# A change to a kernel

A Trainium2 kernel in Tile. Each change is traced through the code before it is run; then its result is given, and at the end why.

## The inputs

From the reference program:

~~~python
D_MODEL = 1024
BATCH = 1
SEQ = 256
DEPTH = 2
N_MIXERS = 2
N_ATTN_LAYERS = (DEPTH + 1) // 2
N_HGRN_LAYERS = DEPTH // 2
ATT_HEADS = 16
ATT_HEAD_DIM = 64
ATT_KV_HEADS = 2
Q_LORA_RANK = 256
IDX_HEADS = 8
IDX_DIM = 128
INDEX_TOPK = 256
Q_BLOCK = 128
ATT_KV_DIM = ATT_KV_HEADS * ATT_HEAD_DIM
ATT_IN_DIM = Q_LORA_RANK + 2 * ATT_KV_DIM + IDX_DIM + IDX_HEADS
HGRN_EXPAND = 128
HGRN_HEADS = D_MODEL // HGRN_EXPAND
HGRN_F_DIM = HGRN_HEADS * HGRN_EXPAND
HGRN_V_DIM = D_MODEL // HGRN_HEADS
HGRN_CHUNK = 64
HGRN_IN_DIM = 2 * HGRN_F_DIM + D_MODEL + D_MODEL
D_FF = -(-8 * D_MODEL // (3 * 256)) * 256
ROPE_THETA = 500000.0
ATT_ROT_DIM = ATT_HEAD_DIM // 4
IDX_ROT_DIM = IDX_DIM // 4
DEEPNORM_ALPHA = (2 * DEPTH) ** 0.25
DEEPNORM_BETA = (8 * DEPTH) ** -0.25
LN_EPS = 1e-5
RMS_EPS = 1e-6
DEPTH_2 = 1
CHUNK = 64
GLA_HEADS = 4
GLA_DK = 128
GLA_DV = 256
GLA_LOWRANK = 16
GLA_GATE_TEMP = 16.0
MLA_HEADS = 8
MLA_Q_LORA = 384
MLA_KV_LORA = 256
MLA_NOPE = 128
def setup_inputs(seed=0):
    out = dict(first_inputs(seed))
    for name, value in second_inputs(seed + 1).items():
        if name != "x":
            out[name + "_2"] = value
    return out
def setup_inputs(seed=0):
    import zlib
    import numpy as np
    out = dict(_drawn_inputs(seed))
    spreads = {}
    factors = {'att_g_cq': 7.5,
     'att_g_ik': 7.673,
     'att_b_ik': 8.0,
     'hgrn_g_norm': 7.647,
     'gla_norm_2': 27.536,
     'q_norm_2': 8.0,
     'kv_norm_2': 8.0,
     'b_gate_2': 8.0,
     'post_mix_norm_2': 3.307,
     'pre_ffn_norm_2': 3.423,
     'post_ffn_norm_2': 17.106,
     'b_a2_2': 3.976}
    for name, (base, spread) in spreads.items():
        noise = np.random.default_rng([zlib.crc32(name.encode()), seed]).standard_normal(out[name].shape)
        drawn = base * np.exp(spread * noise) if base else spread * noise
        out[name] = __import__('jax').numpy.asarray(drawn.astype(out[name].dtype))
    for name, factor in factors.items():
        out[name] = (out[name] * factor).astype(out[name].dtype)
    return out
~~~

## The kernel

This version passes the check below. Parts that the changes do not touch are left out, as marked.

~~~python
import contextlib
import math
import numpy as np
import concourse.bass as bass
from concourse import mybir
F32 = mybir.dt.float32
F32R = mybir.dt.float32r
BF16 = mybir.dt.bfloat16
I32 = mybir.dt.int32
U32 = mybir.dt.uint32
AF = mybir.ActivationFunctionType
ALU = mybir.AluOpType
AX = mybir.AxisListType
P = 128
D = 1024
DFF = 2816
ALPHA = 4.0 ** 0.25
LN_EPS = 1e-5
RMS_EPS = 1e-6
# ... lines 20 to 37 left out
def _consts():
# ... lines 39 to 47 left out
    for l in range(7):
# ... lines 49 to 51 left out
        lev.append(np.where(late, (r >= mid) & (r <= t), (r > t) & (r < mid)))
        if l:
            msk.append(((r % 64 // (2 * h) == t // (2 * h)) & ((r % (2 * h)) < h))[:, :64][:, late[0, :64]])
    lev.append(r <= t)
# ... lines 56 to 65 left out
    off, cols = {}, 0
    for k, v in c.items():
        off[k] = (cols, v.shape[1])
        cols += v.shape[1]
    return np.ascontiguousarray(np.concatenate(list(c.values()), 1).astype(np.float32)), off
CONSTS, OFF = _consts()
class Net:
    def __init__(self, tc, ins, consts, out, ctx):
        self.tc, self.nc, self.ins, self.consts, self.out = tc, tc.nc, ins, consts, out
        pool = lambda name, bufs, **kw: ctx.enter_context(tc.tile_pool(name=name, bufs=bufs, **kw))
        self.cp = pool("cp", 1)
        self.sb = {k: pool(k, n) for k, n in BUFS.items()}
        ps = bass.MemoryType.PSUM
# ... lines 79 to 91 stand in the diff
                    i, last[i.engine].name,
                    mybir.DependencyInfo(mybir.DependencyClass.NoSync, mybir.DependencyReason.DATA), reason="later",
                )
    def tile(self, tag, shape, dt, name):
        return self.sb[tag].tile(list(shape), dt, tag=tag, name=name)
    def w4(self, shape=(P, D), dt=F32, name="w4"):
        return self.tile("w4", shape, dt, name)
    def g4(self, shape=(P, D), dt=F32, name="g4"):
        return self.tile("g4", shape, dt, name)
    def w2(self, s, shape=(P, 512), dt=F32, name="w2"):
        return self.tile("w2a" if s == 0 else "w2b", shape, dt, name)
    def w1(self, s, shape=(P, 256), dt=F32, name="w1"):
        return self.tile("w1a" if s == 0 else "w1b", shape, dt, name)
    def sm(self, s, n=8, dt=F32, name="sm"):
        return self.tile("sma" if s == 0 else "smb", (P, n), dt, name)
    def xt(self, name="xt"):
        return self.tile("xt", (P, 8, P), F32R, name)
    def bank(self, tag, shape=(P, 512), name=None):
        tag = BANKS.get(tag, tag)
        return self.ps[tag].tile(list(shape), F32, tag=tag, name=name or tag)
    def const(self, key, rows=P):
        o, n = OFF[key]
        return self.consts[0:rows, o : o + n]
    def load(self, tile, src, queue=None):
# ... lines 116 to 124 left out
    def row(self, src, tile, queue=None):
        n = src.shape[0]
        return self.load(tile[:, :n], src[None, :].to_broadcast([P, n]), queue)
    def halves(self, hi, lo, src, eng=None):
        self.nc.scalar.activation(hi, src, AF.Copy)
        if eng is None:
            self.nc.vector.tensor_sub(lo, src, hi.bitcast(F32))
            return
        for i in range(0, src.shape[-1], PIECE):
            c = slice(i, min(i + PIECE, src.shape[-1]))
            eng.tensor_sub(lo[:, c], src[:, c], hi[:, c].bitcast(F32))
    def unit(self, view, src, n, key=None):
        raw = self.tile("raw", (P, 1024), F32, "raw")
        hi = self.tile("rhi", (P, 1024), F32R, "rhi")
        lo = self.tile("rlo", (P, 1024), F32R, "rlo")
        self.nc.sync.dma_start(view(raw), src)
        self.halves(hi[:, :n], lo[:, :n], raw[:, :n], self.nc.gpsimd if key in ON_POOL else None)
        return hi, lo
    def group(self, w, c0, cn, K, key=None, k=0):
        KT = K // P
        step = max(1, 1024 // cn)
        res = []
        for k0 in range(k, KT, step):
            kt = min(step, KT - k0)
            hi, lo = self.unit(
                lambda raw: raw[:, : kt * cn].rearrange("p (k n) -> p k n", k=kt),
                w[k0 * P : (k0 + kt) * P, c0 : c0 + cn].rearrange("(k p) n -> p k n", p=P),
                kt * cn, key,
            )
# ... lines 154 to 159 stand in the diff
        mm(out, xh, wl, start=False, stop=False)
        mm(out, xl, wh, start=False, stop=stop)
    def proj(self, out, X, grp, sl=slice(None)):
        n = len(grp)
        for i, (k, wh, wl) in enumerate(grp):
            self.mm3(out, X[0][:, k, :], X[1][:, k, :], wh[:, sl], wl[:, sl], i == 0, i == n - 1)
    def copy(self, out, in_, site):
        if site in ON_ACT:
            self.nc.scalar.activation(out, in_, AF.Copy)
        else:
            self.nc.vector.tensor_copy(out, in_)
    def scaled(self, out, in_, scale, site):
        if site in ON_ACT:
            self.nc.scalar.activation(out, in_, AF.Copy, scale=scale)
        else:
            self.nc.vector.tensor_scalar(out, in_, scale, None, ALU.mult)
    def blocksT(self, blocks, tag="t"):
        tp = self.bank(tag, (P, 4, P))
        for j, b in enumerate(blocks):
            self.nc.tensor.transpose(tp[:, j, :], b, self.ident)
        return tp[:, : len(blocks), :]
    def cols(self, src, a, n):
        return [src[:, (a + j) * P : (a + j + 1) * P] for j in range(n)]
    def splitT(self, src, hi, lo, nb, tag="t"):
        for a in range(0, nb, 4):
            m = min(4, nb - a)
            self.halves(hi[:, a : a + m, :], lo[:, a : a + m, :], self.blocksT(self.cols(src, a, m), tag))
    def newT(self, src, tag="t"):
# ... lines 188 to 193 stand in the diff
        return r
    def rstd(self, s, src, n, eps):
        self.nc.vector.tensor_scalar(src, src, eps, None, ALU.add)
        return self.root(s, src, n)
    def meanvar(self, s, views):
        st = self.sm(s, 12, name="st")
        for i, v in enumerate(views):
            self.nc.vector.bn_stats(st[:, 6 * i : 6 * i + 6], v)
        mv = self.sm(s, 2, name="mv")
        self.nc.vector.bn_aggr(mv, st[:, : 6 * len(views)])
        return mv
    def meansq(self, src, dst, junk, n):
        self.nc.scalar.activation(junk[:, : src.shape[-1]], src, AF.Square, scale=n ** -0.5, accum_out=dst)
    def ln_residual(self, t, ys, g, b):
        nc, X = self.nc, self.X[t]
        for n in range(2):
            h = X[:, n * 512 : (n + 1) * 512]
            nc.vector.scalar_tensor_tensor(h, h, ALPHA, ys[n], ALU.mult, ALU.add)
        mv = self.meanvar(t, [X[:, 0:512], X[:, 512:1024]])
        r = self.rstd(t, mv[:, 1:2], 1, LN_EPS)
        for n in range(2):
            c = slice(n * 512, (n + 1) * 512)
            nc.vector.scalar_tensor_tensor(X[:, c], X[:, c], mv[:, 0:1], g[:, c], ALU.subtract, ALU.mult)
            nc.vector.scalar_tensor_tensor(X[:, c], X[:, c], r, b[:, c], ALU.mult, ALU.add)
    def ln_rows(self, l, i):
        return [self.row(self.ins[k][l, i], self.w4(name=k)) for k in ("ln_g", "ln_b")]
    def norm_heads(self, s, o, heads, d, dst):
        nc = self.nc
        sq = self.w2(s, (P, heads, d), name="sq")
        nc.scalar.activation(sq, o, AF.Square, scale=d ** -0.5)
        ss = self.sm(s, heads, name="ss")
        nc.vector.tensor_reduce(ss, sq, AX.X, ALU.add)
        r = self.rstd(s, ss, heads, RMS_EPS)
        nc.vector.tensor_tensor(
            dst.rearrange("p (h d) -> p h d", h=heads), o, r[:, :heads, None].to_broadcast([P, heads, d]), ALU.mult
        )
    def tables(self, s, o, n, eng):
        nc = self.nc
        pf = self.sm(s, 2, name="pos")
# ... lines 233 to 236 left out
        for t in range(2):
            eng.tensor_scalar(ang[:, t * n : (t + 1) * n], self.inv[:, o : o + n], pf[:, t : t + 1], None, ALU.mult)
        M = 12582912.0
        def rnd(dst, src, c):
            eng.tensor_scalar(dst, src, c, M, ALU.mult, ALU.add)
            eng.tensor_scalar(dst, dst, -M, None, ALU.add)
        def take(src, k, piece):
            if eng is nc.vector:
                eng.scalar_tensor_tensor(r, k, -piece, src, ALU.mult, ALU.add)
                return
            eng.tensor_scalar(tmp, k, piece, None, ALU.mult)
            eng.tensor_tensor(r, src, tmp, ALU.subtract)
        def pieces(value, bits, count):
            res = []
            for _ in range(count):
                e = math.floor(math.log2(value)) - bits + 1
                x = math.floor(value / 2.0 ** e) * 2.0 ** e
                res.append(x)
                value -= x
            return res
        big, small = pieces(math.pi * 4096, 6, 6), pieces(math.pi, 10, 4)
        rnd(k1, ang, 1.0 / (math.pi * 4096))
        src = ang
# ... lines 260 to 263 left out
        src = ang
# ... lines 265 to 269 left out
        eng.tensor_scalar(a, a, 2.0, None, ALU.mult)
        eng.tensor_tensor(a, a, k0, ALU.subtract)
        eng.tensor_tensor(a, a, a, ALU.mult)
        eng.tensor_scalar(a, a, -2.0, 1.0, ALU.mult, ALU.add)
        def finish():
            nc.scalar.activation(s, r, AF.Sin)
            nc.scalar.activation(tmp, r, AF.Sin, scale=0.5)
            eng.tensor_tensor(tmp, tmp, tmp, ALU.mult)
            eng.tensor_scalar(tmp, tmp, -2.0, 1.0, ALU.mult, ALU.add)
            three = lambda x: x.rearrange("p (t n) -> p t n", t=2)
            eng.tensor_tensor(self.cos[:, :, o : o + n], three(tmp), three(a), ALU.mult)
            eng.tensor_tensor(self.sin[:, :, 1, o : o + n], three(s), three(a), ALU.mult)
            eng.tensor_scalar(self.sin[:, :, 0, o : o + n], self.sin[:, :, 1, o : o + n], -1.0, None, ALU.mult)
        return finish
    def rope(self, t, x, heads, half, off, site):
# ... lines 285 to 288 left out
        new = self.w1 if n <= 256 else self.w2
        m1, m2 = (new(t, (P, n), name=k).rearrange("p (h s e) -> p h s e", h=heads, s=2) for k in ("m1", "m2"))
        c = self.cos[:, t, off : off + half]
        s = self.sin[:, t, :, off : off + half]
        e1, e2, e3 = (nc.gpsimd if site + k in ON_POOL else nc.vector for k in "abc")
        e1.tensor_tensor(m1, v, c[:, None, None, :].to_broadcast(sh), ALU.mult)
        e2.tensor_tensor(m2, v[:, :, ::-1, :], s[:, None, :, :].to_broadcast(sh), ALU.mult)
        e3.tensor_tensor(v, m1, m2, ALU.add)
    def setup(self):
# ... lines 298 to 306 stand in the diff
        self.cos = self.cp.tile([P, 2, n], F32, name="cos")
        self.sin = self.cp.tile([P, 2, 2, n], F32, name="sin")
        both = self.load(self.cp.tile([P, P + n], F32, name="ident"), self.consts[:, 0 : P + n], nc.scalar)
        self.ident, self.inv = both[:, :P], both[:, P:]
        self.posi = [self.cp.tile([P, 2], I32, name=f"pos{i}") for i in range(2)]
        for i, (pos, q) in enumerate(((ins["positions"], nc.scalar), (ins["positions_2"], nc.gpsimd))):
            self.load(self.posi[i], pos.rearrange("o (t p) -> p (o t)", p=P), q)
        self.nhalf = self.cp.tile([P, 8], F32, name="nhalf")
# ... lines 315 to 317 left out
        nc.scalar.activation(self.sm(0, 1, name="sin"), self.one, AF.Sin)
        self.negI = self.cp.tile([P, P], BF16, name="negI")
        nc.vector.tensor_scalar(self.negI, self.ident, NEG, None, ALU.mult)
    def turner(self, dst, src=None):
        def turn(t):
            dst[t] = self.newT(self.X[t] if src is None else src[t])
        return turn
    def dsa(self, dst):
        nc, ins = self.nc, self.ins
        w_in, w_uq, w_iq, w_o = (ins[k][0] for k in ("att_w_in", "att_w_uq", "att_w_iq", "att_w_o"))
        gv = self.row(ins["vec_a"], self.w4(name="vec_a"))
        gcq, gik, bik = gv[:, 0:256], gv[:, 256:384], gv[:, 384:512]
        cmask = self.load(self.w4((P, 256), name="cmask"), self.const("cmask"))
# ... lines 331 to 337 stand in the diff
            a = self.bank("dA%d" % t)
            self.proj(a[:, :384], XT[t], w["A"])
# ... lines 340 to 352 stand in the diff
            nc.vector.tensor_copy(kd[:, :, ::3, :], k[:, :, None, :].to_broadcast([P, 2, 2, 64]))
            tp = self.blocksT(self.cols(kd.rearrange("p g s d -> p (g s d)"), 0, 4), T[t])
            self.copy(kT[:, :, :, t * P : (t + 1) * P], tp.rearrange("p (g e) d -> p g e d", g=2), "d_kT")
        def inB(t):
# ... lines 357 to 363 stand in the diff
            nc.vector.tensor_scalar(wi[t], a[:, 256:264], 8 ** -0.5 * 128 ** -0.5, None, ALU.mult)
            ki = self.w1(t, (P, P), name="ki")
            nc.vector.scalar_tensor_tensor(ki, a[:, 128:256], mv[:, 0:1], gik, ALU.subtract, ALU.mult)
            nc.vector.scalar_tensor_tensor(ki, ki, r, bik, ALU.mult, ALU.add)
            self.rope(t, ki[:, None, :], 1, 16, 8, "rx%d" % t)
# ... lines 369 to 376 stand in the diff
        def score(t, n):
            nk = (t + 1) * P
            sc = keep[t][:, 128:384]
            prev = sc if n else cmask[:, 256 - nk :]
            per = 512 // nk
            qiT = self.w2(t, (P, 4, P), name="qiT")
            up(t, n, w["iq"], 1.0, 4, 16, 8, qiT, "ri")
            for h0 in range(0, 4, per):
                a = self.bank("dS%d" % t, (P, per, nk))
                for j in range(per):
                    nc.tensor.matmul(a[:, j, :], qiT[:, h0 + j, :], kiT[:, :nk], start=True, stop=True)
                rl = self.w2(t, (P, per, nk), name="rl")
# ... lines 389 to 392 left out
                for j in range(per):
                    h = 4 * n + h0 + j
                    nc.vector.scalar_tensor_tensor(
                        sc[:, :nk], rl[:, j, :], wi[t][:, h : h + 1], prev[:, :nk], ALU.mult, ALU.add
                    )
                    prev = sc
        def pick(t):
            nk = (t + 1) * P
# ... lines 401 to 403 left out
            for _ in range(8):
                m8 = self.sm(t, 8, name="m8")
                nc.vector.max(m8, src[:, :nk])
                nc.vector.match_replace(work[:, :nk], m8, src[:, :nk], -FMAX)
                src = work
            out = keep[t][:, 384:512].bitcast(BF16)
            nc.vector.tensor_tensor(out[:, :nk], work[:, :nk], sc[:, :nk], ALU.is_ge)
        def query(t, n):
            if n == 0:
                qT[t] = self.w4((P, 8, P), name="qT")
            up(t, n, w["uq"], 0.125, 8, 8, 0, qT[t][:, 4 * n : 4 * n + 4, :], "rq")
        def attend(t, g):
            nk = (t + 1) * P
            per = 512 // nk
# ... lines 418 to 446 stand in the diff
            elif key == "A2":
                w["A"] += self.group(w_in, 0, 384, D, "dsa_A2", 4)
# ... lines 449 to 455 stand in the diff
            if s == 0:
                w["r"] = self.tables(0, 0, 24, nc.vector)
            else:
# ... lines 459 to 478 stand in the diff
        p = self.w2(s, (P, per, nk), name="p")
        for j in range(per):
            nc.scalar.activation(p[:, j, :], L[:, j, :], AF.Exp, bias=nm[:, j : j + 1], accum_out=ss[:, j : j + 1])
# ... lines 482 to 490 stand in the diff
        at = [sum(CHUNKS[:i]) for i in range(len(CHUNKS))]
        last = len(CHUNKS) - 1
        groups, sil, hT = {}, {}, {}
        def group(key, ci, w, *args):
            if (key, ci) not in groups:
                groups[key, ci] = self.group(w, *args)
            return groups[key, ci]
        def first(ci, t):
            cn = CHUNKS[ci]
            a = self.bank("a")
            self.proj(a[:, :cn], HT[t], group("g", ci, wg, at[ci], cn, D))
            sil[ci, t] = self.w2(t, name="sil")
            nc.scalar.activation(sil[ci, t][:, :cn], a[:, :cn], AF.Silu)
        def second(ci, t):
            cn = CHUNKS[ci]
            a = self.bank("a")
            self.proj(a[:, :cn], HT[t], group("u", ci, wu, at[ci], cn, D))
            nc.vector.tensor_mul(sil[ci, t][:, :cn], a[:, :cn], sil[ci, t][:, :cn])
        def turned(ci, t):
            h = hT[ci, t] = (self.w2(t, (P, 4, P), F32R, name="hth"), self.w2(t, (P, 4, P), F32R, name="htl"))
            self.splitT(sil[ci, t], h[0], h[1], CHUNKS[ci] // P)
        def down(ci, t, part):
            cn = CHUNKS[ci]
            grp = group("d", ci, wd[at[ci] : at[ci] + cn, :], 0, 1024, cn)
            half = len(grp) // 2
            for k, wh, wl in grp if ci == last else grp[part * half : part * half + half]:
                for n in (part,) if ci == last else range(2):
                    c = slice(n * 512, (n + 1) * 512)
                    self.mm3(
                        Y[t][n], hT[ci, t][0][:, k, :], hT[ci, t][1][:, k, :], wh[:, c], wl[:, c],
# ... lines 521 to 527 stand in the diff
            middle = [m + x for m, x in zip(middle, ASIDE)]
        self.run(
            " ".join([(HEAD0, HEAD1, HEAD2)[i], *middle, (TAIL0, TAIL1, TAIL2)[i]]),
            {"g": first, "u": second, "h": turned, "d": down, "n": lambda t: finish(t, Y[t]), "z": turn, "x": beside},
        )
    def ffn_ln(self, i, HT, dst, aside=None, scale=None):
        ins = self.ins
        g, b = self.ln_rows(i, 1)
        def finish(t, y):
            self.ln_residual(t, y, g, b)
            if scale is not None:
                src[t] = self.rms_scaled(t, scale)
        src = None if scale is None else [None, None]
        turn = self.turner(dst, src)
        self.ffn(i, HT, ins["ffn_w_gate"][i], ins["ffn_w_up"][i], ins["ffn_w_down"][i], finish, turn, aside)
    def hgrn_bound(self):
        nc, ins = self.nc, self.ins
        lg = [self.w2(0, (8, P), name="lg") for _ in range(2)]
        for i in range(2):
            self.load(lg[i], ins["hgrn_lb_logits"][i].rearrange("(a b) -> a b", b=P))
        mx = self.w2(0, (8, P), name="mx")
# ... lines 549 to 559 left out
    def hgrn_consts(self):
        nc, ins, mx = self.nc, self.ins, self.bound
        stage = [self.w4(name="stage") for _ in range(3)]
        sel = self.load(stage[0][0:8, :], self.const("sel", 8)).rearrange("p (a b) -> p a b", a=8)
        lb = self.w4(name="lb")
        for n in range(2):
            tp = self.bank("t", (P, 4, P))
            for j in range(4):
                nc.tensor.matmul(tp[:, j, :], sel[:, n * 4 + j, :], mx, start=True, stop=True)
            c = slice(n * 512, (n + 1) * 512)
            self.copy(lb[:, c], tp.rearrange("p a b -> p (a b)"), "h_lb")
        lev = self.w4(dt=F32R, name="lev")
        nc.vector.tensor_copy(lev, self.load(stage[1], self.const("lev")))
        msk = self.w1(1, (P, 6, 32), mybir.dt.uint8, name="msk")
        o, n = OFF["msk"]
        both = self.load(stage[2][:, : n + P + 64], self.consts[:, o : o + n + P + 64])
# ... lines 576 to 582 left out
    def hgrn(self, XT, dst):
        nc, ins = self.nc, self.ins
        w_in, w_o = ins["hgrn_w_in"][0], ins["hgrn_w_o"][0]
        lb, lev, msk, suf, id64, gn = self.hgrn_held
        fg, q, v, sg, qT, kT, lf, dg = ([None, None] for _ in range(8))
        def evac(kind, t, n, a):
            c = slice(n * 512, (n + 1) * 512)
# ... lines 590 to 597 left out
            else:
                nc.scalar.activation(o, a, AF.Sigmoid)
                u = self.w2(t, name="u")
                nc.vector.scalar_tensor_tensor(u, o, 1.0, lb[:, c], ALU.subtract, ALU.mult)
                nc.vector.scalar_tensor_tensor(o, o, 2.0 ** -64, u, ALU.max, ALU.subtract)
        def logs(t):
            lf[t] = (self.tile("rhi", (P, D), F32R, "lfh"), self.tile("rlo", (P, D), F32R, "lfl"))
            for n in range(2):
                c = slice(n * 512, (n + 1) * 512)
                x = self.w2(t, name="lf")
                nc.scalar.activation(x, fg[t][:, c], AF.Ln)
                self.halves(lf[t][0][:, c], lf[t][1][:, c], x)
                nc.vector.tensor_scalar(fg[t][:, c], fg[t][:, c], -1.0, 1.0, ALU.mult, ALU.add)
        def turned(t):
            dg[t] = self.sm(t, 8, name="dg")
            qT[t], kT[t] = self.w4((P, 8, P), name="qT"), self.w4((P, 8, P), name="kT")
            for n in range(2):
                c, b = slice(n * 512, (n + 1) * 512), slice(4 * n, 4 * n + 4)
                qk = self.w2(t, (P, 4, P), name="qk")
                nc.gpsimd.tensor_tensor(qk.rearrange("p h d -> p (h d)"), q[t][:, c], fg[t][:, c], ALU.mult)
                nc.vector.tensor_reduce(dg[t][:, b], qk, AX.X, ALU.add)
                self.copy(qT[t][:, b, :], self.blocksT(self.cols(q[t], 4 * n, 4), "hT"), "h_qT")
                self.copy(kT[t][:, b, :], self.blocksT(self.cols(fg[t], 4 * n, 4), "hT"), "h_kT")
        S = [None]
        def state():
            S[0] = self.w4((P, 8, P), name="S")
            for n in range(2):
                c = slice(n * 512, (n + 1) * 512)
                a = self.bank("hE")
                nc.tensor.matmul(a, suf, lf[0][0][:, c], start=True, stop=False)
                nc.tensor.matmul(a, suf, lf[0][1][:, c], start=False, stop=True)
                e = self.w2(0, name="e")
                nc.scalar.activation(e, a, AF.Exp)
                nc.vector.tensor_mul(e, e, fg[0][:, c])
                a = self.bank("hS", (P, 4, P))
# ... lines 633 to 639 left out
        def pair(t, i):
            hs = slice(2 * i, 2 * i + 2)
# ... lines 642 to 645 left out
            eng.tensor_tensor(
                b, id64[:, None, :].to_broadcast([P, 2, 64]),
                dg[t][:, hs].rearrange("p (j o) -> p j o", o=1).to_broadcast([P, 2, 64]), ALU.mult,
            )
            for l0 in range(0, 7 + t, 2):
                m = min(2, 7 + t - l0)
                x = self.bank("hx%d" % (l0 // 2), (P, 2, 2, P), name="lx")
                rhs = lev[:, l0 * P : (l0 + m) * P].rearrange("p (l n) -> p l n", l=m)
                for j in range(2):
                    c = slice((2 * i + j) * P, (2 * i + j + 1) * P)
                    nc.tensor.matmul(x[:, j, :m, :], lf[t][0][:, c], rhs, start=True, stop=False)
                    nc.tensor.matmul(x[:, j, :m, :], lf[t][1][:, c], rhs, start=False, stop=True)
                e = self.w2(l0 // 2 % 2, (P, 2, 2, P), name="e")
                nc.scalar.activation(e[:, :, :m, :], x[:, :, :m, :], AF.Exp)
                for l in range(l0, l0 + m):
                    y = e[:, :, l - l0, :]
                    if l == 7:
                        nc.vector.tensor_mul(y, y, qT[t][:, hs, :])
                        continue
                    nc.vector.tensor_mul(part(y, l, 1), part(y, l, 1), part(qT[t][:, hs, :], l, 1))
                    eng = nc.gpsimd if "h_k%d" % l in ON_POOL else nc.vector
                    eng.tensor_tensor(part(y, l, 0), part(y, l, 0), part(kT[t][:, hs, :], l, 0), ALU.mult)
                lv = self.bank("hv%d" % (l0 // 2), (P, 2, 2, 64), name="lv")
# ... lines 669 to 680 left out
                for l in range(max(l0, 1), min(l0 + m, 7)):
                    m3 = msk[:, l - 1, :].rearrange("p (b e) -> p b e", e=64 >> l)
                    nc.vector.copy_predicated(
                        part(b, l, 1), m3[:, None, :, :].to_broadcast([P, 2] + list(m3.shape[1:])),
# ... lines 685 to 688 left out
            if i % 2 == 0:
                self.ho = self.bank("ho", (P, 4, P), name="o")
# ... lines 691 to 698 left out
        groups, ys, rows, OT = {}, ([], []), [], [None, None]
        at = {"f0": 1024, "f1": 1536, "q0": 0, "q1": 512, "i0": 2048, "i1": 2560, "g0": 3072, "g1": 3584}
        def project(key, t):
            if key not in groups:
                groups[key] = self.group(w_in, at[key], 512, D, "hgrn_" + key)
            a = self.bank("hP")
            self.proj(a, XT[t], groups[key])
            evac(key[0], t, int(key[1]), a)
        def gated(t, n):
            if n == 0:
                OT[t] = (self.xt("oh"), self.xt("ol"))
# ... lines 710 to 747 left out
    def add_rms(self, t, ys, g):
# ... lines 749 to 754 left out
        for n, c in enumerate(cs):
            X = self.X[t][:, c]
            nc.vector.scalar_tensor_tensor(X, yg[n], r, X, ALU.mult, ALU.add)
    def block2(self, XT):
# ... lines 759 to 767 left out
        raw = self.load(self.w1(1, (P, P), name="raw"), self.const("suf64"))
# ... lines 769 to 783 left out
        def low_rank(t, a, n, row, dst):
            ss = self.sm(t, 1, name="ss")
# ... lines 786 to 829 left out
        groups = {}
# ... lines 831 to 837 left out
        def decay(t, part):
# ... lines 839 to 851 left out
            hi, lo = self.w2(t, dt=F32R, name="lah"), self.w2(t, dt=F32R, name="lal")
            self.halves(hi, lo, z)
            a = self.bank("md")
            nc.tensor.matmul(a, suf, hi, start=True, stop=False)
            nc.tensor.matmul(a, suf, lo, start=False, stop=True)
            tp = self.bank("mi", (P, 4, 2))
            for h in range(4):
                nc.tensor.matmul(tp[:, h, :], z[:, h * P : (h + 1) * P], ind, start=True, stop=True)
            nc.scalar.activation(z, a, AF.Exp, scale=1.0 / 16)
            for c in (1, 0):
                nc.vector.scalar_tensor_tensor(kg[t][:, c, :], z, ind[:, c : c + 1], kg[t][:, 0, :], ALU.mult, ALU.mult)
            dec[t] = self.sm(t, 8, name="dec")
            nc.scalar.activation(dec[t], tp.rearrange("p h c -> p (h c)"), AF.Exp, scale=1.0 / 16)
        state, go = [None], {}
        def gla(t, c):
            if c == 0:
                go[t] = [self.bank("mo", (P, 2, 256), name="o") for _ in range(2)]
            o = go[t]
            r = slice(c * 64, (c + 1) * 64)
            S = self.w4((P, 4, 256), name="S")
            for m in range(2):
                a = self.bank("mk", (P, 2, 256), name="kv")
# ... lines 874 to 881 left out
                else:
                    for j in range(2):
                        h = 2 * m + j
                        d = dec[t][:, h * 2 + c : h * 2 + c + 1]
                        nc.vector.scalar_tensor_tensor(
                            S[:, h, :], state[0][:, h, :], d, a[:, j, :], ALU.mult, ALU.add
# ... lines 888 to 892 left out
        def gla_gate(t):
            for n in range(2):
# ... lines 895 to 897 left out
                nc.gpsimd.tensor_tensor(o3, o3, gn[:, None, :].to_broadcast([P, 2, 256]), ALU.mult)
        def gla_norm(t):
            for m in range(2):
                c = slice(m * 512, (m + 1) * 512)
                self.norm_heads(t, go[t][m], 2, 256, v[t][:, c])
                nc.vector.tensor_mul(v[t][:, c], v[t][:, c], sg[t][:, c])
        uq = w("w_uq").rearrange("(k p) (h c) -> p k h c", p=P, c=192)
        ukv = w("w_ukv").rearrange("(k p) (h c) -> p k h c", p=P, c=256)
        def heads_unit(src, k, c0, cn, key):
            hi, lo = self.unit(
                lambda raw: raw[:, : 8 * cn].rearrange("p (h c) -> p h c", h=8), src[:, k, :, c0 : c0 + cn], 8 * cn, key
            )
            return k, hi[:, : 8 * cn], lo[:, : 8 * cn]
        def feat(dst, h, grp, xT, scale, key):
            a = self.bank("mf", (P, 2, 256))
            for j in range(2):
                c = slice((h + j) * P, (h + j + 1) * P)
                for i, (k, wh, wl) in enumerate(grp):
                    xh, xl = (x[:, k, :, :].rearrange("p t n -> p (t n)") for x in xT)
                    self.mm3(a[:, j, :], wh[:, c], wl[:, c], xh, xl, i == 0, i == len(grp) - 1)
            o = dst[:, h % 4 : h % 4 + 2, :]
            self.scaled(o, a, scale, key)
        scale = 192 ** -0.5
        qpT = self.w4((P, 2, 4, P), name="qpT")
        qnT, knT, vm = ([None] * 2 for _ in range(3))
        def heads_group(key, src, n, c0, cn):
            if key not in groups:
                groups[key] = [heads_unit(src, k, c0, cn, "b2_" + key) for k in range(n)]
            return groups[key]
        def q_pe(t):
            a = self.bank("mq")
            self.proj(a, (cqT[0][:, :, t, :], cqT[1][:, :, t, :]), heads_group("qp", uq, 3, 128, 64))
            qp = self.w2(t, (P, 8, 64), name="qp")
            self.scaled(qp, a.rearrange("p (h d) -> p h d", h=8), scale, "qp")
            self.rope(t, qp, 8, 32, 24, "mq%d" % t)
            self.copy(qpT[:, t, :, :], self.blocksT(self.cols(qp.rearrange("p h d -> p (h d)"), 0, 4), "mt"), "qpT")
        def q_nope(h):
            if h % 4 == 0:
                qnT[h // 4] = self.w4((P, 4, 256), name="qnT")
            feat(qnT[h // 4], h, heads_group("qn", uq, 3, 0, 128), cqT, scale, "qn%d" % h)
# ... lines 938 to 941 left out
        def value(t, n):
            if n == 0:
                vm[t] = self.w4(name="vm")
            a = self.bank("mv")
            c = slice(n * 512, (n + 1) * 512)
            self.proj(a, (ckT[0][:, :, t, :], ckT[1][:, :, t, :]), heads_group("vm", ukv, 2, 128, 128), c)
            self.copy(vm[t][:, c], a, "vm%d" % n)
        OM = [None, None]
        def attend(t, b):
            nk = (t + 1) * P
            per = 512 // nk
            if b == 0:
                OM[t] = (self.xt("oh"), self.xt("ol"))
            oT = self.bank("mO", (P, 4, P), name="oT")
            for h0 in range(4 * b, 4 * b + 4, per):
                L = self.bank("mL", (P, per, nk), name="L")
                nc.tensor.matmul(L, mq, mk[:, None, 256 - nk :].to_broadcast([P, per, nk]), start=True, stop=False)
                for j in range(0, per, 2):
                    nc.tensor.matmul(
                        L[:, j : j + 2, :], qpT[:, t, (h0 + j) // 2, :], kpT[:, :, :nk], start=False, stop=False
                    )
                for j in range(per):
                    h = h0 + j
                    nc.tensor.matmul(
                        L[:, j, :], qnT[h // 4][:, h % 4, t * P : (t + 1) * P], knT[h // 4][:, h % 4, :nk],
                        start=False, stop=j == per - 1,
                    )
                pT = self.softmaxT(t, L, per, nk, "m%d" % ((h0 // per) % 2))
                for j in range(per):
                    h = h0 + j
                    for kc in range(t + 1):
                        nc.tensor.matmul(
                            oT[:, h % 4, :], vm[kc][:, h * P : (h + 1) * P], pT[:, j * (t + 1) + kc, :],
                            start=kc == 0, stop=kc == t,
                        )
            c = slice(4 * b, 4 * b + 4)
            self.halves(OM[t][0][:, c, :], OM[t][1][:, c, :], oT)
        gate, rows = [[None, None], [None, None]], {}
        bg, w_gate = w("b_gate"), w("w_gate")
        def gates(i, n, t):
            key, c0 = ("gate", i, n), i * D + n * 512
            if key not in groups:
                groups[key] = self.group(w_gate, c0, 512, D, "b2_gate")
                rows[key] = self.row(bg[c0 : c0 + 512], self.w2(1, name="bg"))
            if n == 0:
                gate[i][t] = self.g4(name="gate")
            a = self.bank("mg")
            self.proj(a, XT[t], groups[key])
            o = gate[i][t][:, n * 512 : (n + 1) * 512]
# ... lines 991 to 995 left out
        def mix_turn(t):
            mT[t] = self.newT(gate[0][t])
        def out(key, X, tag, n, t):
            if (key, n) not in groups:
                groups[key, n] = self.group(w(key), n * 512, 512, D, "b2_" + key)
            a = self.bank(tag)
            self.proj(a, X, groups[key, n])
            return a
        def gla_out(n, t):
            o = gate[0][t][:, n * 512 : (n + 1) * 512]
            nc.vector.tensor_mul(o, out("w_o_gla", vT[t], "mG", n, t), o)
        def mla_out(n, t):
            c = slice(n * 512, (n + 1) * 512)
            g, o = gate[1][t][:, c], gate[0][t][:, c]
            nc.vector.tensor_mul(g, out("w_o_mla", OM[t], "mM", n, t), g)
            nc.vector.tensor_add(o, o, g)
        HT, src, ys, wide = [None, None], [None, None], ([], []), {}
        def mix_out(n, t):
            ys[t].append(out("w_out", mT[t], ("y0", "y1")[t], n, t))
# ... lines 1015 to 1020 left out
        self.run(
            MIX,
            {
                "P": project, "d": decay, "s": gla, "G": gla_gate, "N": gla_norm, "qp": q_pe, "qn": q_nope, "kn": k_nope,
                "vm": value, "a": attend, "g": gates, "vt": gla_turn, "og": gla_out, "om": mla_out, "mt": mix_turn,
                "o": mix_out, "n": close, "z": self.turner(HT, src),
            },
        )
        og = self.row(w("post_ffn_norm"), self.w4(name="og"))
        def finish(t, y):
            self.add_rms(t, y, og)
            for n, q in enumerate((nc.sync, nc.scalar)):
# ... lines 1033 to 1039 stand in the diff
}
ON_ACT = {
    "d_k", "d_kT", "d_relu0", "d_relu1", "d_s0", "d_s1", "d_up00", "d_up10", "d_up11", "d_v", "h_g", "h_kT", "h_lb",
    "h_qT", "ha", "haT", "kg", "kn2", "kn6", "kp", "kpT", "pTm1", "pd0", "pd1", "qg", "qgT", "qn2", "qn4", "qp",
    "sg", "vg", "vm0", "vm1",
}
BANKS = {
    "dA0": "y0", "dA1": "y0", "dB0": "a", "dB1": "y0", "dU0": "a", "dU1": "y0", "dS0": "t", "dS1": "y1", "dT0": "t",
    "dT1": "y1", "dL0": "a", "dL1": "a", "dO0": "t", "dO1": "t", "dP0": "t", "dP1": "y1", "hP": "a", "hT": "t",
    "hE": "a", "hS": "y1", "ho": "y1", "hG": "t", "hx0": "t", "hx1": "t", "hx2": "t", "hx3": "t", "hv0": "y0",
    "hv1": "y0", "hv2": "y1", "hv3": "y1", "mP": "a", "mt": "y0", "mz": "t", "md": "t", "mi": "y1", "mo": "y1",
    "mk": "t", "mf": "a", "mq": "a", "mv": "y0", "mO": "y0", "mL": "a", "mP0": "t", "mP1": "t", "mg": "y1",
    "mG": "y1", "mM": "a",
# ... lines 1053 to 1060 stand in the diff
    "d.1.0.1 d.1.1.0 d.1.1.1"
)
HEAD1 = (
    "g.0.0 u.0.0 Z g.0.1 u.0.1 g.1.0 h.0.0 g.1.1 u.1.0 h.0.1 d.0.0.0 d.0.1.0 d.0.1.1 h.1.0 u.1.1 d.0.0.1 h.1.1 d.1.0.0 "
    "d.1.0.1 d.1.1.0 d.1.1.1"
)
HEAD2 = (
    "g.0.0 u.0.0 Z g.0.1 h.0.0 u.0.1 d.0.0.0 d.0.0.1 g.1.0 g.1.1 h.0.1 u.1.0 d.0.1.0 d.0.1.1 h.1.0 u.1.1 d.1.0.0 h.1.1 "
# ... lines 1069 to 1098 left out
BUFS = dict(raw=4, rhi=9, rlo=9, xt=6, w4=10, g4=4, w2a=4, w2b=4, w1a=5, w1b=5, sma=20, smb=20)
def build(tc, ins, consts, out, stop=None):
    with contextlib.ExitStack() as ctx:
        net = Net(tc, ins, consts, out, ctx)
        net.setup()
        def halt(name):
            if name == stop:
                for t in range(2):
                    tc.nc.sync.dma_start(out[0, t * P : (t + 1) * P, :], net.X[t])
# ... lines 1108 to 1112 left out
        net.ffn_ln(0, H0, X1, [net.angles, net.hgrn_bound, net.hgrn_consts])
# ... lines 1114 to 1119 left out
        net.ffn_ln(1, H1, X2, scale=g)
# ... lines 1121 to 1137 left out
def kernel(**inputs):
# ... lines 1139 to 1151 left out
    out = nc.dram_tensor("out_0_dram", (1, 2 * P, D), F32, kind="ExternalOutput").ap()
# ... lines 1153 to 1156 left out
~~~

## The check

Each version is built for the chip and then run in the instruction-level simulator with its race detector on. The run must end, and the outputs must be finite and agree with the reference within bounds. A version can fail by a data race, a semaphore race, a deadlock, NaN or inf, wrong values, a read of memory that it has not written, or a refusal by the build. The simulator fills memory that was never written with NaN and refuses most reads of bytes that still belong to an earlier tile. Tile gives a tile its slot at its first write; tiles of one tag take their slots in the order in which the code first writes them, while other ready work may be reordered; a deadlock over slots is found when the kernel is built. The race detector takes semaphore waits and drains, with what follows from them, as order. Queue order serves between TensorE's matmuls and transposes, except in the row-tile case below; on another engine it does not order a compute instruction's write after an earlier compute instruction's read, whatever the distance. It also counts as data races, when nothing orders them, two engines on one PSUM bank and 32-partition quadrant, reads included; two matmuls from different row tiles of one tiling mode into one bank and quadrant; and two Pool instructions in which different Q7 cores both read or both write the same 16 partitions, the cores being counted from each operand's start partition. A wait on an engine's compute instruction covers its earlier compute instructions. Most reads of SBUF or PSUM bytes last written under another tensor's name are refused, padding included.

## Change 1, to the kernel above

~~~diff
--- before.py
+++ after.py
@@ -79,13 +79,14 @@
         self.ps = {k: pool("ps" + k, 2, space=ps) for k in ("a", "t", "y0", "y1")}
         self.pin = tc.keep_in_program_order
         self.carried = None
+        self.under = []
     @contextlib.contextmanager
-    def later(self):
+    def later(self, *engines):
         traced = self.nc.cur_bb.bb.instructions
         n = len(traced)
         last = {i.engine: i for i in traced}
         yield
-        engines = {self.nc.vector.engine, self.nc.scalar.engine, self.nc.tensor.engine}
+        engines = {e.engine for e in engines}
         for i in traced[n:]:
             if i.engine in engines and i.engine in last:
                 self.tc.add_manual_dep(
@@ -154,6 +155,17 @@
             for j in range(kt):
                 res.append((k0 + j, hi[:, j * cn : (j + 1) * cn], lo[:, j * cn : (j + 1) * cn]))
         return res
+    def whole(self, w, K):
+        res = []
+        for k in range(K // P):
+            raw = self.tile(("rhi", "rlo")[k % 2], (P, 1024), F32, "whole")
+            self.nc.sync.dma_start(raw, w[k * P : (k + 1) * P, :])
+            res.append(raw)
+        return res
+    def proj4(self, out, xT, grp, sl):
+        n = len(grp)
+        for k, w in enumerate(grp):
+            self.nc.tensor.matmul(out, xT[:, k, :], w[:, sl], start=k == 0, stop=k == n - 1)
     def mm3(self, out, xh, xl, wh, wl, start, stop):
         mm = self.nc.tensor.matmul
         mm(out, xh, wh, start=start, stop=False)
@@ -188,6 +200,10 @@
         X = (self.xt("xh"), self.xt("xl"))
         self.splitT(src, X[0], X[1], 8, tag)
         return X
+    def rstd_aside(self, s, src, n, scale, eps):
+        v = self.sm(s, n, name="rv")
+        self.nc.gpsimd.tensor_scalar(v, src, scale, eps, ALU.mult, ALU.add)
+        return self.root(s, v, n)
     def root(self, s, v, n):
         r = self.sm(s, n, name="rs")
         self.nc.gpsimd.tensor_tensor(r, v, self.nhalf[:, :n], ALU.pow)
@@ -298,9 +314,12 @@
         nc, ins = self.nc, self.ins
         warm = self.w2(1, (P, 1024), BF16, name="warm")
         nc.gpsimd.memset(warm, 0.0)
-        a = self.bank("y1")
-        for i in range(WARM):
-            nc.tensor.matmul(a, warm[:, 0:P], warm[:, 512:1024], start=i == 0, stop=i == WARM - 1)
+        def keep_warm(count):
+            a = self.bank("a")
+            for i in range(count):
+                nc.tensor.matmul(a, warm[:, 0:P], warm[:, 512:1024], start=i == 0, stop=i == count - 1)
+        self.keep_warm = keep_warm
+        keep_warm(WARM)
         self.X = [self.cp.tile([P, D], F32, name=f"x{t}") for t in range(2)]
         self.load(self.X[0], ins["x"][0, 0:P, :], nc.sync)
         n = len(INV)
@@ -331,7 +350,7 @@
         kT = self.w4((P, 2, 2, 256), name="kT")
         kiT = self.w4((P, 256), name="kiT")
         XT, cq, vs, wi, qT, OT = ([None] * 2 for _ in range(6))
-        w = {}
+        w, turned_last = {}, [None]
         keep = [self.w4(name="keep") for _ in range(2)]
         T = ("dT0", "dT1")
         def inA(t):
@@ -340,13 +359,12 @@
             ss = self.sm(t, 1, name="ss")
             n = self.w1(t, name="cqn")
             self.meansq(a[:, :256], ss, n, 256)
-            r = self.rstd(t, ss, 1, RMS_EPS)
+            r = self.rstd_aside(t, ss, 1, 1.0, RMS_EPS)
             nc.vector.scalar_tensor_tensor(n, a[:, :256], r, gcq, ALU.mult, ALU.mult)
             k = self.w1(t, (P, 2, 64), name="k")
             self.copy(k, a[:, 256:384].rearrange("p (g d) -> p g d", g=2), "d_k")
-            c = self.xt("cq")
-            cq[t] = (c[:, 0:2, :], c[:, 2:4, :])
-            self.splitT(n, cq[t][0], cq[t][1], 2, T[t])
+            cq[t] = self.tile("xt", (P, 2, P), F32, "cq")
+            nc.scalar.activation(cq[t], self.blocksT(self.cols(n, 0, 2), T[t]), AF.Copy)
             self.rope(t, k, 2, 8, 0, "rk%d" % t)
             kd = self.w2(t, (P, 2, 4, 64), name="kd")
             nc.gpsimd.memset(kd, 0.0)
@@ -357,7 +375,7 @@
             a = self.bank("dB%d" % t)
             self.proj(a[:, :264], XT[t], w["B"])
             mv = self.meanvar(t, [a[:, 128:256]])
-            r = self.rstd(t, mv[:, 1:2], 1, LN_EPS)
+            r = self.rstd_aside(t, mv[:, 1:2], 1, 1.0, LN_EPS)
             vs[t] = keep[t][:, 0:128]
             self.copy(vs[t], a[:, 0:128], "d_v")
             wi[t] = self.sm(t, 8, name="wi")
@@ -369,8 +387,8 @@
             self.copy(kiT[:, t * P : (t + 1) * P], self.blocksT([ki], T[t])[:, 0, :], "d_kiT")
         def up(t, n, grp, scale, heads, half, off, dst, site):
             a = self.bank("dU%d" % t)
-            self.proj(a, cq[t], grp, slice(n * 512, (n + 1) * 512))
-            s = self.w2(t, name="up")
+            self.proj4(a, cq[t], grp, slice(n * 512, (n + 1) * 512))
+            s = turned_last[0] = self.w2(t, name="up")
             self.scaled(s, a, scale, "d_s%d" % n)
             self.rope(t, s.rearrange("p (h d) -> p h d", h=heads), heads, half, off, "%s%d%d" % (site, t, n))
             self.copy(dst, self.blocksT(self.cols(s, 0, 4), T[t]), "d_up%d%d" % (t, n))
@@ -418,29 +436,36 @@
             nsel = keep[t][:, 384:512].bitcast(BF16)
             if g == 0:
                 OT[t] = (self.xt("oh"), self.xt("ol"))
-            if True:
-                oT = self.bank("dO%d" % t, (P, 4, P), name="oT")
-                for i, h0 in enumerate(range(0, 8, per)):
-                    L = self.bank("dL%d" % t, (P, per, nk), name="L")
+            oT = self.bank("dO%d" % t, (P, 4, P), name="oT")
+            def logits(h0, i):
+                L = self.bank("dL%d" % t, (P, per, nk), name="L")
+                for j in range(0, per, 2):
                     nc.tensor.matmul(
-                        L, self.negI, nsel[:, None, :nk].to_broadcast([P, per, nk]), start=True, stop=False
+                        L[:, j : j + 2, :], qT[t][:, g * 4 + (h0 + j) // 2, :], kT[:, g, :, :nk],
+                        start=j == 0, stop=False,
                     )
-                    for j in range(0, per, 2):
+                nc.tensor.matmul(
+                    L, self.negI, nsel[:, None, :nk].to_broadcast([P, per, nk]), start=False, stop=True
+                )
+                return self.softmax(t, L, per, nk, "d%d" % (i % 2))
+            def values(h0, pT):
+                for j in range(per):
+                    h = h0 + j
+                    e = (h % 2) * 64
+                    for kc in range(t + 1):
                         nc.tensor.matmul(
-                            L[:, j : j + 2, :], qT[t][:, g * 4 + (h0 + j) // 2, :], kT[:, g, :, :nk],
-                            start=False, stop=j == per - 2,
+                            oT[e : e + 64, h // 2, :], vs[kc][:, g * 64 : (g + 1) * 64],
+                            pT[:, j * (t + 1) + kc, :], start=kc == 0, stop=kc == t,
                         )
-                    pT = self.softmaxT(t, L, per, nk, "d%d" % (i % 2))
-                    for j in range(per):
-                        h = h0 + j
-                        e = (h % 2) * 64
-                        for kc in range(t + 1):
-                            nc.tensor.matmul(
-                                oT[e : e + 64, h // 2, :], vs[kc][:, g * 64 : (g + 1) * 64],
-                                pT[:, j * (t + 1) + kc, :], start=kc == 0, stop=kc == t,
-                            )
-                b = slice(g * 4, g * 4 + 4)
-                self.halves(OT[t][0][:, b, :], OT[t][1][:, b, :], oT)
+                if h0 + per == 8:
+                    b = slice(g * 4, g * 4 + 4)
+                    self.halves(OT[t][0][:, b, :], OT[t][1][:, b, :], oT)
+            for i, h0 in enumerate(range(0, 8, per)):
+                self.flow(
+                    lambda h0=h0, i=i: logits(h0, i),
+                    lambda p, i=i: self.probsT(t, p, "d%d" % (i % 2)),
+                    lambda pT, h0=h0: values(h0, pT),
+                )
         def load(key):
             if key == "A":
                 w[key] = self.group(w_in, 0, 384, 512, "dsa_A")
@@ -449,7 +474,12 @@
             elif key == "B":
                 w[key] = self.group(w_in, 384, 264, D, "dsa_B")
             else:
-                w[key] = self.group({"iq": w_iq, "uq": w_uq}[key], 0, 1024, 256, "dsa_" + key)
+                w[key] = self.whole({"iq": w_iq, "uq": w_uq}[key], 256)
+        def load_out():
+            nc.gpsimd.tensor_copy(self.sm(1, 1, name="gate"), turned_last[0][:, 0:1])
+            for n in range(2):
+                with self.later(nc.gpsimd):
+                    groups[n] = self.group(w_o, n * 512, 512, D, "dsa_o")
         def turned(t):
             XT[t] = self.newT(self.X[t], T[t])
         def angles(s):
@@ -459,20 +489,28 @@
                 self.angles = self.tables(1, 24, 32, nc.gpsimd)
         steps = {
             "X": lambda t: self.load(self.X[t], ins["x"][0, t * P : (t + 1) * P, :], nc.sync),
-            "w": load, "x": turned, "r": angles, "f": lambda: w["r"](), "A": inA, "B": inB, "s": score, "p": pick, "q": query, "a": attend,
+            "w": load, "x": turned, "W": lambda: self.keep_warm(WARM_X), "r": angles, "f": lambda: w["r"](), "wo": load_out, "F": lambda: self.flow(), "A": inA, "B": inB, "s": score, "p": pick, "q": query, "a": attend,
         }
         groups, ys, rows = {}, ([], []), []
         def out(n, t):
             if not rows:
                 rows.extend(self.ln_rows(0, 0))
-            if n not in groups:
-                groups[n] = self.group(w_o, n * 512, 512, D, "dsa_o")
             ys[t].append(self.bank(("y0", "y1")[t]))
             self.proj(ys[t][n], OT[t], groups[n])
         def close(t):
             self.ln_residual(t, ys[t], *rows)
         self.run(DSA, {**steps, "o": out, "n": close, "z": self.turner(dst)})
-    def softmaxT(self, s, L, per, nk, site):
+    def flow(self, *stages):
+        under = self.under
+        if stages:
+            under.insert(0, [stages[0](), stages[1:]])
+        for i, block in enumerate(list(under)):
+            if i or not stages:
+                for stage in block[1] if not stages else block[1][:1]:
+                    block[0] = stage(block[0])
+                block[1] = block[1][1:] if stages else ()
+        self.under = [b for b in under if b[1]]
+    def softmax(self, s, L, per, nk, site):
         nc = self.nc
         nm, ss, rc = (self.sm(s, 4, name=k) for k in ("nm", "ss", "rc"))
         nc.vector.tensor_reduce(nm[:, :per], L, AX.X, ALU.max, negate=True)
@@ -482,9 +520,13 @@
         nc.vector.reciprocal(rc[:, :per], ss[:, :per])
         for j in range(per):
             self.scaled(p[:, j, :], p[:, j, :], rc[:, j : j + 1], "p" + site)
+        return p
+    def probsT(self, s, p, site):
         pT = self.w2(s, (P, 4, P), name="pT")
         self.copy(pT, self.blocksT(self.cols(p.rearrange("p h k -> p (h k)"), 0, 4), site[0] + "P%d" % s), "pT" + site)
         return pT
+    def softmaxT(self, s, L, per, nk, site):
+        return self.probsT(s, self.softmax(s, L, per, nk, site), site)
     def ffn(self, i, HT, wg, wu, wd, finish, turn=None, aside=None):
         nc = self.nc
         Y = [[self.bank(k) for n in range(2)] for k in ("y0", "y1")]
@@ -521,7 +563,7 @@
                         ci == 0 and k == 0, ci == last and k == len(grp) - 1,
                     )
         def beside(i):
-            with self.later():
+            with self.later(nc.vector, nc.scalar, nc.tensor):
                 aside[i]()
         middle = [MIDDLE.replace("C", str(c)) for c in range(2, last - 1)]
         if aside:
@@ -1033,7 +1075,7 @@
                 c = slice(n * 512, (n + 1) * 512)
                 q.dma_start(self.out[0, t * P : (t + 1) * P, c], self.X[t][:, c])
         self.ffn(2, HT, w("w_ffn_gate"), w("w_ffn_up"), w("w_ffn_down"), finish)
-WARM = 10
+WARM, WARM_X = 10, 13
 PIECE = 256
 ON_POOL = {
     "b2_g0", "b2_kn", "b2_vm", "b2_w_out", "dsa_o", "h_d", "h_k2", "h_k5", "hgrn_f0", "hgrn_q1", "rk0b",
@@ -1053,8 +1095,8 @@
 }
 CHUNKS = [512] * 5 + [256]
 DSA = (
-    "x.0 X.1 x.1 w.A w.A2 r.0 f w.iq A.0 w.B B.0 s.0.0 A.1 B.1 w.uq s.1.0 s.0.1 q.1.0 q.0.0 p.0 s.1.1 q.0.1 a.0.0 "
-    "q.1.1 p.1 a.0.1 a.1.0 a.1.1 o.0.0 o.1.0 n.0 o.0.1 z.0 o.1.1 n.1 r.1"
+    "r.0 f x.0 X.1 x.1 W w.A w.A2 w.iq A.0 w.B B.0 s.0.0 A.1 B.1 w.uq s.1.0 s.0.1 s.1.1 q.0.0 q.0.1 q.1.0 p.0 q.1.1 wo "
+    "a.0.0 a.0.1 p.1 a.1.0 o.0.0 a.1.1 o.1.0 n.0 F o.0.1 z.0 o.1.1 n.1 r.1"
 )
 HEAD0 = (
     "g.0.0 u.0.0 Z g.0.1 h.0.0 g.1.0 g.1.1 u.1.0 u.0.1 h.1.0 d.0.0.0 h.0.1 d.0.0.1 d.0.1.0 u.1.1 d.0.1.1 h.1.1 d.1.0.0 "
~~~

### Trace

1. The hunks, in order.
 - `self.under = []`; `later(*engines)` takes its engine set from the caller.
 - `whole` loads K/128 F32 tiles [128,1024], alternating tags `rhi`/`rlo`. `proj4` issues one fp32 matmul per k.
 - `rstd_aside` puts the eps add on Pool.
 - `keep_warm` moves the warm matmuls to bank `a`, with a second burst at `W`.
 - `cq` becomes one F32 tile [128,2,128] of tag `xt`.
 - `up` uses `proj4` and records `turned_last`.
 - `attend` is split into `logits`, `probsT`, `values`, run by `flow`. The mask matmul goes last.
 - `w_o` loads move to `wo`, behind a Pool gate; `flow()` runs at `F`; `softmax` is separated from `probsT`.
 - The DSA order changes.

2. `later`. `ffn` passes vector, scalar and tensor, the same set as before. `load_out` passes Pool after its own `nc.gpsimd.tensor_copy(...)`, so `last` holds a Pool entry. The edges point from later Pool work to earlier Pool work, so they form no cycle.

3. `whole` and its slots. K=256 gives k=0 in `rhi` and k=1 in `rlo`. Units per tag: A 2, A2 2, iq 1, B 3 (step 1024//264 = 3, KT 8), uq 1, w_o 8. When the w_o units arrive, uq may hold one slot: 1+8 = 9, equal to `rhi=9`. The last reader of uq, `q.1.1`, is written before `wo`. The slots suffice.

4. `proj4`. `xT[:, k, :]` is F32 [128,128] for k=0,1 and `w[:, sl]` is F32 [128,512], one 2 KiB bank. `cq[t]` is fully written by the ACT copy of two blocks. The operands are legal and written.

5. `rstd_aside`. Does Pool touch PSUM here? `ss` and `mv` are `sm` tiles in SBUF, and `v` is written before `root` reads it. It does not.

6. Warm matmuls. `warm` is memset in full and stays live until `W`, holding one of four `w2b` slots. The bank result is never read. Closed.

7. `logits`. For t=0, per=4: j=0 has `start=True`, which clears the written bits of the whole bank on all quadrants. j=2 goes to other columns with clear bits and overwrites. The mask matmul over all 512 columns then adds. For t=1, per=2: one matmul starts, then the mask adds. The sum is the same as before.

8. `flow`, by hand. Attend blocks: a.0.0 gives 1,2; a.0.1 gives 3,4; a.1.0 gives 5 to 8; a.1.1 gives 9 to 12 (nk=256, per=2, h0=0,2,4,6).
 - Call 1: `under.insert(0, [...])` gives [1:(probsT, values)]; i=0 is skipped.
 - Call 2: logits 2, then block 1 runs probsT. Left: [2:(probsT, values), 1:(values)].
 - Call 3: logits 3, probsT 2, values 1.
 - So in the steady state values N runs at call N+2.
 - Values 4 runs in call 6, inside a.1.0 and before `o.0.0`. `out(n, t)` takes n first, so `o.0.0` and `o.1.0` both read OT[0], which is complete. `o.0.1` and `o.1.1`, the readers of OT[1], come after `F`.

9. Middle trip, t=1 g=0, blocks 5 to 8: values run at calls 7, 8, 9, 10, in h0 order 0, 2, 4, 6. At block 8, `if h0 + per == 8` is true and `halves` reads an `oT` whose four column blocks are all written. Correct.

10. The flush. After call 12: block 12 (h0=6) holds (probsT, values), block 11 (h0=4) holds (values), and block 10 is done. `self.under` is [12, 11], newest first. At `F`, does the flush keep h0 order? `for i, block in enumerate(list(under))` starts with block 12, and `for stage in block[1] if not stages else block[1][:1]` runs every remaining stage of it before block 11 is touched:
 - probsT 12;
 - values 12: h=6,7 write `oT[e : e + 64, 3, :]`, and 6+2 == 8, so `self.halves(OT[t][0][:, b, :], OT[t][1][:, b, :], oT)` is emitted;
 - values 11: h=4,5 write `oT[..., 2, :]`, after the read.

11. What does that read meet? `oT` of this group is `dO1`, tag `t`, first written by values 9 at call 11. Blocks 9 and 10 wrote columns 0:256, and block 12 wrote 384:512. Columns 256:384 have had no write under this name. Does Tile repair it by reordering? Dependencies follow the traced accesses: the later matmul overlaps an earlier read, so it is ordered after that read. No schedule puts it first. Tag `t` has two slots, used by many transposes and by earlier `oT` tiles, so the bytes belong to an earlier tile.

12. Could the start flag fill the columns? `start=kc == 0` clears written bits over bank and quadrants, not data; the Trainium skill's PSUM page says only bits are cleared and the unwritten bytes keep their old data. Nothing else writes columns 256:384.

13. Slots, for an earlier build deadlock. Tag `t` in attention holds one `oT` and one transpose, and t=1 transposes use `y1`. For example, call 5 has probsT 4 in one slot and the g=1 `oT` in the other, after the g=0 `oT` was released in call 4. Tag `w2b` at call N+1 holds at most p N, p N+1, pT N-1 and pT N, which is four. Tag `y0` holds the two ys[0] banks; both ys[1] banks in `y1` come after the flush's transpose. No cycle appears. The parser in `run` is left out.

14. Gate read. `turned_last[0]` is the `up` tile of `q.1.1`, t=1, still held by that read. Fine.

15. Weighing. One certain fault stands: the flush at `F` evacuates t=1, g=1 before the h=4,5 products are written, so `halves` reads 128 columns of PSUM that still hold another tile's data. It precedes any output comparison, and no build refusal or deadlock is seen on the printed lines. The forecast is a refused read of unwritten or foreign bytes; wrong values would follow only if such reads were allowed.

Verdict before the run: it reads memory that it has not written, or goes out of bounds (chance of passing: 4 in 100).

### Result

The version read memory that it had not written, or went out of bounds.

~~~text
RuntimeError: Attempt to read data for psum tensor oT_1028 (id: 58) accessed memory that's potentially conflicting with
  - oT_811 (line 112, 
~~~

## Trying a fix

Steps 10 and 11 found it: `oT_1028`, the refused read, fits the last group's `oT`, whose unwritten columns still hold `oT_811`, made at line 112 in `bank`; the message is cut there. A repair must flush oldest first; `flow` alone sets that order.

~~~diff
--- before.py
+++ after.py
@@ -505,5 +505,5 @@
         if stages:
             under.insert(0, [stages[0](), stages[1:]])
-        for i, block in enumerate(list(under)):
+        for i, block in enumerate(under[:] if stages else under[::-1]):
             if i or not stages:
                 for stage in block[1] if not stages else block[1][:1]:
~~~

At `F`, block 11 now writes columns 256:384, then block 12 runs `probsT`, writes 384:512 and evacuates a full `oT`. The steady calls keep their order. No tile is added: the flush transpose still takes one `y1` bank before `o.0.1`, and its `pT` one of four `w2b` slots. What remains is a race or wrong value that the refused read hid; none shows on the printed lines. Chance of passing: 88 in 100.

The patched version passed the check.

The run confirms that the reversed flush removes the refused read and leaves no race, deadlock or wrong value that the check sees; the patched version was not run on a chip. It cures the fault and adds no wait beyond the intended order. It gives up, at `F`, the steady calls' habit of placing a newer block's `probsT` ahead of an older block's `values`. The try's "must" is too strict: a flush that ran `probsT` 12, `values` 11 and `values` 12 would also write every column before the read. No other printed line of `flow` needs mending.

## Why change 1 failed

The deciding rule is the check's refusal of bytes that still belong to an earlier tile. Before the change, the loop over `h0` emitted every group's products, and `halves` stood after that loop, so the read always came last in program order. A chip would be harmed too (not run): by the Trainium skill's PSUM page, `first_mm` clears bits and not data, so `halves` would copy stale values into block 6 of `OT[1]`.

The trace in hindsight. The forecast was right. Step 10 decided it, by unrolling the flush newest first; steps 11 and 12 turned that order into a read of columns 256:384 before their first write under that name. Their counts hold: t=1 gives `per` = 2 and four blocks per group, and `values` 9 runs in call 11. The failing run settles that the build completed, so the slot counts of steps 3 and 13 met no build deadlock, and the patched version passed with the same tiles. Steps 8 and 9 already showed that the steady-state calls keep h0 order, leaving the flush as the only misordered place. Step 13 left the parser in `run` open. The call numbers of steps 8 to 11, and the fix, rest on that left-out code running the tokens of `DSA` in the order written; the printed lines do not show this, and both runs fit it.

To carry over. When a software pipeline keeps its blocks newest first, unroll the final flush as well as the steady state, and check that every block sharing one accumulator tile has written its part before the whole tile is read.
